# A change to a kernel

A Trainium2 kernel in Tile. Each change is traced through the code before it is run; then its result is given, and at the end why.

## The reference

~~~python
import math
import jax, jax.numpy as jnp
from jax import lax
import numpy as np
D_MODEL = 1024
BATCH = 1
SEQ = 4096
DEPTH = 1
D_MIX = D_MODEL
D_POOL = D_MIX // 2
D_CONV = D_MIX - D_POOL
POOL_WINDOWS = (2, 4, 8, 16)
N_POOL_GROUPS = len(POOL_WINDOWS)
POOL_GROUP_W = D_POOL // N_POOL_GROUPS
CONV_WIDTH = 31
N_CONV_GROUPS = 8
LN_EPS = 1e-5
DEEPNORM_ALPHA = (2.0 * DEPTH) ** 0.25
DEEPNORM_BETA = (8.0 * DEPTH) ** -0.25
IN_SPLITS = (D_POOL, D_POOL, 2 * D_CONV, D_CONV)
D_IN = sum(IN_SPLITS)
kernel_name = "hybrid_pool_conformer_conv_adaln_deepnorm"
def layer_norm(x, eps=LN_EPS):
    x32 = x.astype(jnp.float32)
    mu = jnp.mean(x32, axis=-1, keepdims=True)
    var = jnp.mean(jnp.square(x32 - mu), axis=-1, keepdims=True)
    return ((x32 - mu) * lax.rsqrt(var + eps)).astype(x.dtype)
def causal_multiscale_pool(u):
    b, s, _ = u.shape
    ug = u.reshape(b, s, N_POOL_GROUPS, POOL_GROUP_W).astype(jnp.float32)
    cs = jnp.cumsum(ug, axis=1)
    t = jnp.arange(1, s + 1, dtype=jnp.float32)
    outs = []
    for g, w in enumerate(POOL_WINDOWS):
        cg = cs[:, :, g]
        lagged = jnp.pad(cg[:, :-w], ((0, 0), (w, 0), (0, 0)))
        count = jnp.minimum(t, float(w))[:, None]
        outs.append((cg - lagged) / count)
    pooled = jnp.stack(outs, axis=2)
    return (pooled - ug).astype(u.dtype)
def causal_depthwise_conv(v, w_dw, b_dw):
    y = lax.conv_general_dilated(
        v, w_dw,
        window_strides=(1,),
        padding=[(CONV_WIDTH - 1, 0)],
        dimension_numbers=("NWC", "WIO", "NWC"),
        feature_group_count=v.shape[-1],
    )
    return y + b_dw
def setup_inputs(seed: int = 0) -> dict:
    key = jax.random.key(seed)
    ks = jax.random.split(key, 20)
    f32 = jnp.float32
    nrm = lambda k, shape, s: (jax.random.normal(k, shape, f32) * s)
    inputs = {
        "x": nrm(ks[0], (BATCH, SEQ, D_MODEL), 1.0),
        "c": nrm(ks[1], (BATCH, D_MODEL), 1.0),
        "w_ada": nrm(ks[2], (D_MODEL, 3 * D_MODEL), 0.5 * D_MODEL ** -0.5),
        "b_ada": nrm(ks[3], (3 * D_MODEL,), 0.01),
        "w_in": nrm(ks[4], (D_MODEL, D_IN), D_MODEL ** -0.5),
        "b_in": nrm(ks[5], (D_IN,), 0.01),
        "w_pool": nrm(ks[6], (N_POOL_GROUPS, POOL_GROUP_W, POOL_GROUP_W), DEEPNORM_BETA * POOL_GROUP_W ** -0.5),
        "b_pool": nrm(ks[7], (N_POOL_GROUPS, POOL_GROUP_W), 0.01),
        "ls_pool": 1.0 + nrm(ks[8], (D_POOL,), 0.02),
        "w_dw": nrm(ks[9], (CONV_WIDTH, 1, D_CONV), CONV_WIDTH ** -0.5),
        "b_dw": nrm(ks[10], (D_CONV,), 0.01),
        "ln_conv_g": 1.0 + nrm(ks[11], (D_CONV,), 0.02),
        "ln_conv_b": nrm(ks[12], (D_CONV,), 0.01),
        "w_pw": nrm(ks[13], (D_CONV, D_CONV), DEEPNORM_BETA * D_CONV ** -0.5),
        "b_pw": nrm(ks[14], (D_CONV,), 0.01),
        "w_out": nrm(ks[15], (D_MIX, D_MODEL), DEEPNORM_BETA * D_MIX ** -0.5),
        "b_out": nrm(ks[16], (D_MODEL,), 0.01),
        "ln_post_g": 1.0 + nrm(ks[17], (D_MODEL,), 0.02),
        "ln_post_b": nrm(ks[18], (D_MODEL,), 0.01),
    }
    return inputs
def reference(x, c, w_ada, b_ada, w_in, b_in, w_pool, b_pool, ls_pool, w_dw, b_dw,
              ln_conv_g, ln_conv_b, w_pw, b_pw, w_out, b_out, ln_post_g, ln_post_b):
    for _ in range(DEPTH):
        mod = jax.nn.silu(c) @ w_ada + b_ada
        shift, scale, gate = jnp.split(mod, 3, axis=-1)
        h = layer_norm(x) * (1.0 + scale[:, None, :]) + shift[:, None, :]
        proj = h @ w_in + b_in
        o1 = IN_SPLITS[0]
        o2 = o1 + IN_SPLITS[1]
        o3 = o2 + IN_SPLITS[2]
        u_a, z_a, glu_b, z_b = proj[..., :o1], proj[..., o1:o2], proj[..., o2:o3], proj[..., o3:]
        pooled = causal_multiscale_pool(u_a)
        y_a = jnp.einsum("bsgc,gcd->bsgd", pooled, w_pool) + b_pool
        y_a = y_a.reshape(y_a.shape[0], y_a.shape[1], D_POOL) * ls_pool * jax.nn.silu(z_a)
        v = glu_b[..., :D_CONV] * jax.nn.sigmoid(glu_b[..., D_CONV:])
        v = causal_depthwise_conv(v, w_dw, b_dw)
        v = jax.nn.silu(layer_norm(v) * ln_conv_g + ln_conv_b)
        y_b = (v @ w_pw + b_pw) * jax.nn.silu(z_b)
        y = jnp.concatenate([y_a, y_b], axis=-1) @ w_out + b_out
        x = layer_norm(DEEPNORM_ALPHA * x + gate[:, None, :] * y) * ln_post_g + ln_post_b
    return x
_first_inputs = setup_inputs
def setup_inputs(seed=0):
    import zlib
    import numpy as np
    out = dict(_first_inputs(seed))
    spreads = {}
    factors = {'b_ada': 8.0,
     'b_in': 8.0,
     'b_pool': 8.0,
     'ls_pool': 8.0,
     'b_dw': 8.0,
     'ln_conv_g': 8.0,
     'ln_conv_b': 8.0,
     'b_pw': 8.0,
     'b_out': 8.0,
     'ln_post_g': 2.875,
     'ln_post_b': 5.805}
    for name, (base, spread) in spreads.items():
        noise = np.random.default_rng([zlib.crc32(name.encode()), seed]).standard_normal(out[name].shape)
        drawn = base * np.exp(spread * noise) if base else spread * noise
        out[name] = __import__('jax').numpy.asarray(drawn.astype(out[name].dtype))
    for name, factor in factors.items():
        out[name] = (out[name] * factor).astype(out[name].dtype)
    return out
_narrow_inputs = setup_inputs
def setup_inputs(seed=0):
    out = dict(_narrow_inputs(seed))
    wider = {'ls_pool': 10.66,
     'ln_conv_g': 12.0,
     'ln_conv_b': 12.0,
     'b_pw': 12.0,
     'b_out': 3.46,
     'ln_post_g': 3.25,
     'ln_post_b': 3.23}
    for name, times in wider.items():
        mean = out[name].mean()
        out[name] = (mean + times * (out[name] - mean)).astype(out[name].dtype)
    return out
_drawn_inputs = setup_inputs
def setup_inputs(seed=0):
    import zlib
    import numpy as np
    out = dict(_drawn_inputs(seed))
    spreads = {}
    factors = {}
    for name, (base, spread) in spreads.items():
        noise = np.random.default_rng([zlib.crc32(name.encode()), seed]).standard_normal(out[name].shape)
        drawn = base * np.exp(spread * noise) if base else spread * noise
        out[name] = __import__('jax').numpy.asarray(drawn.astype(out[name].dtype))
    for name, factor in factors.items():
        out[name] = (out[name] * factor).astype(out[name].dtype)
    return out
~~~

## The kernel

This version passes the check below. Parts that the changes do not touch are left out, as marked.

~~~python
import math
from contextlib import ExitStack
import concourse.bass as bass
import concourse.tile as tile
from concourse import mybir
from concourse.masks import make_identity
from concourse._compat import with_exitstack
F32 = mybir.dt.float32
F32R = mybir.dt.float32r
BF16 = mybir.dt.bfloat16
AF = mybir.ActivationFunctionType
ALU = mybir.AluOpType
PSUM = bass.MemoryType.PSUM
DRAM = bass.MemoryType.DRAM
P = 128
S = 4096
D = 1024
DH = 512
T = 512
NSB = S // T
TT = T // P
# ... lines 22 to 42 stand in the diff
    wp = pool("wp")
    xp = pool("xp")
    st = pool("st")
    psa = pool("psa", space=PSUM)
    dr = pool("dr", space=DRAM)
    s2 = pool("s2")
    ident = cst.tile([P, P], F32, name="ident")
    make_identity(nc, ident)
    ones = cst.tile([P, P], F32, name="ones")
# ... lines 52 to 62 stand in the diff
    def acc_bank(name):
        return psa.tile([P, 512], F32, tag="acc", bufs=4, name=name)
    def tp_bank(name):
        return psa.tile([P, 512], F32, tag="tpb", bufs=2, name=name)
    def s2_bank(name):
        return psa.tile([P, 512], F32, tag="s2b", bufs=2, name=name)
    def after(inst, other, sync=False):
# ... lines 70 to 83 stand in the diff
                       ("ls", ls_pool, 4), ("b_dw", b_dw, 4), ("lncg", ln_conv_g, 4),
                       ("lncb", ln_conv_b, 4), ("b_pw", b_pw, 4)):
        view = src if nm == "b_pool" else src.rearrange("(r p) -> r p", p=P)
        nc.scalar.dma_start(vrows[r0 : r0 + n, :], view)
        col[nm] = r0
        r0 += n
    NV = r0
    vps = tp_bank("vps")
# ... lines 92 to 103 stand in the diff
        for kt in range(KT):
            wt = wraw(f"wag_{kt}")
            nc.sync.dma_start(wt, w_ada[kt * P : (kt + 1) * P, 2 * D : 3 * D])
            if kt == 0:
                nc.vector.tensor_scalar(acc, wt, sc[:, 0:1], None, op0=ALU.mult)
            else:
                nc.vector.scalar_tensor_tensor(acc, wt, sc[:, kt : kt + 1], acc, op0=ALU.mult, op1=ALU.add)
    def wada_block(b):
        tiles = []
        for q in range(4):
            if b == 0:
                wt = wp.tile([P, 2, 2, 2 * P], F32, tag=("whi", "wlo")[q % 2], bufs=10, name=f"wa{b}_{q}")
# ... lines 116 to 122 stand in the diff
                                        part * D + b * 256 : part * D + (b + 1) * 256].rearrange(
                                            "(k p) n -> p k n", p=P))
# ... lines 125 to 131 stand in the diff
            if kt == 0:
                nc.vector.tensor_scalar(acc, src, sc[:, 0:1], None, op0=ALU.mult)
            else:
                last = nc.vector.scalar_tensor_tensor(acc, src, sc[:, kt : kt + 1], acc,
                                                      op0=ALU.mult, op1=ALU.add)
        ps = tp_bank(f"mod{b}")
        for i in range(2):
            for j in range(2):
                nc.tensor.matmul(ps[:, 2 * i + j : 2 * i + j + 1], acc[:, 1 - i, j * P : (j + 1) * P],
                                 ones[:, 0:1], start=True, stop=True)
        k0 = 2 * b
        nc.vector.scalar_tensor_tensor(s1[:, k0 : k0 + 2], ps[:, 0:2], 1.0, vec("b_ada", 8 + k0, 2),
                                       op0=ALU.add, op1=ALU.add)
        nc.vector.tensor_tensor(shc[:, k0 : k0 + 2], ps[:, 2:4], vec("b_ada", k0, 2), op=ALU.add)
        nc.vector.tensor_scalar(shn[:, k0 : k0 + 2], shc[:, k0 : k0 + 2], -1.0, None, op0=ALU.mult)
        return last
    def split(hi, lo, src, eng=nc.vector):
        nc.scalar.copy(hi, src)
        eng.tensor_tensor(lo, src, hi.bitcast(F32), op=ALU.subtract)
    def wslot(name):
        return (wp.tile([P, D], F32R, tag="whi", bufs=10, name=f"{name}h"),
                wp.tile([P, D], F32R, tag="wlo", bufs=10, name=f"{name}l"))
    def wraw(name):
# ... lines 155 to 161 stand in the diff
                          w_in[:, n0 * P : (n0 + 1) * P].rearrange("(k p) n -> p k n", p=P))
        return raw
    def win_chunk(n0, eng=nc.vector):
        raw = load_win(n0)
        hi, lo = wslot(f"w{n0}")
        split(hi, lo, raw, eng)
        return hi, lo
    def rstd_from(ve, rs, nmean):
        nc.gpsimd.tensor_tensor(rs[:, 0:1], ve, mhalf[:, 0:1], op=ALU.pow)
        nc.vector.tensor_tensor(rs[:, 1:2], nmean, rs[:, 0:1], op=ALU.mult)
    def stats_dve(src, n, pre, i):
        nh = n // 512
        bs = st.tile([P, nh, 6], F32, tag=f"{pre}bs", bufs=4, name=f"{pre}bs{i}")
        for h in range(nh):
            nc.vector.bn_stats(bs[:, h, :], src[:, h * 512 : (h + 1) * 512])
        mv = st.tile([P, 2], F32, tag=f"{pre}mv", bufs=4, name=f"{pre}mv{i}")
        nc.vector.bn_aggr(mv, bs)
        ve = st.tile([P, 2], F32, tag=f"{pre}ve", bufs=4, name=f"{pre}ve{i}")
        nc.vector.tensor_scalar(ve[:, 0:1], mv[:, 1:2], EPS, None, op0=ALU.add)
        nc.vector.tensor_scalar(ve[:, 1:2], mv[:, 0:1], -1.0, None, op0=ALU.mult)
        rs = st.tile([P, 2], F32, tag=f"{pre}rs", bufs=4, name=f"{pre}rs{i}")
        rstd_from(ve[:, 0:1], rs, ve[:, 1:2])
        return rs
# ... lines 185 to 194 stand in the diff
    shc = cst.tile([P, KT], F32, name="shc")
    shn = cst.tile([P, KT], F32, name="shn")
    gate_bc = cst.tile([P, D], F32, tag="gate", name="gate_bc")
    gbo = cst.tile([P, D], F32, name="gbo")
    bpl = cst.tile([P, MC], F32, name="bpl")
    bu = cst.tile([P, MC], F32, name="bu")
    W = {}
    ph_ctx = ExitStack()
# ... lines 203 to 226 stand in the diff
    def norm_T(sb, bc, k):
        z = ph.tile([P, 2, T], F32, tag="tm", bufs=5, name=f"xk{sb}_{k}")
        nc.sync.dma_start(z, x_t[k * P : (k + 2) * P, sb * T : (sb + 1) * T].rearrange("(k p) s -> p k s", p=P))
        nc.vector.tensor_tensor(z, z, bc[:, 0:1, :].to_broadcast([P, 2, T]), op=ALU.add)
        for j in range(2):
            nc.vector.scalar_tensor_tensor(z[:, j, :], z[:, j, :], s1[:, k + j : k + j + 1], bc[:, 1, :],
                                           op0=ALU.mult, op1=ALU.mult)
        return [z[:, 0, :], z[:, 1, :]]
    def mod_xT(sb, zs, k0):
        xT = []
        for j, z in enumerate(zs):
            k = k0 + j
            h2 = x2_tile(f"x2_{sb}_{k}")
            nc.scalar.activation(h2[:, 0, :], z, AF.Identity, bias=shc[:, k : k + 1])
            nc.vector.scalar_tensor_tensor(h2[:, 1, :], z, shc[:, k : k + 1], h2[:, 0, :].bitcast(F32),
                                           op0=ALU.add, op1=ALU.subtract)
            nc.sync.dma_start(xD[k][sb], h2.bitcast(F32))
            xT.append((h2[:, 0, :], h2[:, 1, :]))
        return xT
    def x2_tile(name):
        return xp.tile([P, 2, T], F32R, tag="x2", bufs=12, name=name)
    def make_xT(sb, tiles, ks):
        xT = []
        for k in ks:
            pb = tp_bank(f"xt{sb}_{k}")
            for t in range(TT):
                transpose(pb[:, t * P : (t + 1) * P], tiles[t][:, k * P : (k + 1) * P])
            h2 = x2_tile(f"x2_{sb}_{k}")
            nc.scalar.activation(h2[:, 0, :], pb, AF.Identity, bias=shc[:, k : k + 1], scale=s1[:, k : k + 1])
            hs = ph.tile([P, T], F32, tag="sg", bufs=2, name=f"hs{sb}_{k}")
# ... lines 257 to 264 stand in the diff
        xT = []
        for k in range(KT):
            h2 = x2_tile(f"x2r_{sb}_{k}")
            nc.gpsimd.dma_start(h2, xD[k][sb].bitcast(F32R))
            xT.append((h2[:, 0, :], h2[:, 1, :]))
        return xT
    def mm3(ps, W, kt, X, first, last):
        a = kt * P
        wh, wl = W[0][:, a : a + P], W[1][:, a : a + P]
        nc.tensor.matmul(ps, wh, X[0], start=first, stop=False)
        nc.tensor.matmul(ps, wh, X[1], start=False, stop=False)
        nc.tensor.matmul(ps, wl, X[0], start=False, stop=last)
    def inproj(xT, Ws, name, bank=acc_bank):
# ... lines 278 to 282 left out
    def fold_u(g, wpl):
# ... lines 284 to 286 left out
        for hb in range(2):
            pb = s2_bank(f"fv{g}_{hb}")
# ... lines 289 to 294 left out
        pb = s2_bank(f"bu{g}")
        nc.tensor.matmul(pb[:, 0:1], wpl[:, g, :], vec("b_in", g), start=True, stop=True)
        nc.scalar.copy(bu[:, g : g + 1], pb[:, 0:1])
    def u_chunk(g):
        raw = wraw(f"wru{g}")
        nc.sync.dma_start(raw, uD[g])
        hi, lo = wslot(f"wu{g}")
        split(hi, lo, raw)
        return hi, lo
    xt_next = [load_x(t) for t in range(TT)]
    for t in range(TT):
        rs = stats_dve(xt_next[t], D, "x", t)
        nc.scalar.activation(xt_next[t], xt_next[t], AF.Identity, bias=rs[:, 1:2], scale=rs[:, 0:1])
# ... lines 308 to 312 left out
    xT = []
    for b in range(4):
        if b < 3:
            wad.append(wada_block(b + 1))
            load_pair(1 + b)
        last = mod_block(b, wad[b])
        xT += make_xT(0, xt_next, range(2 * b, 2 * b + 2))
    for m in range(2):
        W[16 + m] = win_chunk(16 + m, nc.gpsimd)
    for k in range(KT):
        for i in range(2):
# ... lines 324 to 345 stand in the diff
            sg = ph.tile([P, T], F32, tag="sg", bufs=2, name=f"sg{sb}_{m}")
# ... lines 347 to 366 stand in the diff
            nc.sync.dma_start(wpl, w_pool.rearrange("g c d -> c g d"))
            nc.sync.dma_start(lsb[:, :DH], ls_pool.partition_broadcast(P))
            nc.vector.tensor_tensor(wpl, wpl, lsb[:, :DH].rearrange("p (g d) -> p g d", g=MC), op=ALU.mult)
            nc.vector.tensor_tensor(bpl, vec("b_pool", 0, 4), vec("ls", 0, 4), op=ALU.mult)
            for g in range(MC):
                fold_u(g, wpl)
        if sb == 1:
            mod_gate(gbo)
            gb = wraw("gb")
            nc.sync.dma_start(gb, b_ada[2 * D : 3 * D].partition_broadcast(P))
            for h in range(2):
                sl = slice(h * 512, (h + 1) * 512)
                gp = tp_bank(f"gp{h}")
                nc.tensor.matmul(gp, ones, gbo[:, sl], start=True, stop=True)
                nc.vector.tensor_tensor(gate_bc[:, sl], gp, gb[:, sl], op=ALU.add)
# ... lines 382 to 387 stand in the diff
        W[4 + g] = win_chunk(4 + g)
        W[g] = u_chunk(g)
    for n0 in (18, 19):
        W[n0] = win_chunk(n0)
    uh = [None] * MC
    for sb in range(NSB):
        xT = reload_xT(sb)
        for g, w in enumerate(WINDOWS):
            (pz,) = inproj(xT, (W[4 + g],), f"p2z_{sb}_{g}")
# ... lines 397 to 490 stand in the diff
        raw = wraw(f"pwr{q}")
        nc.sync.dma_start(raw.rearrange("p (k n) -> p k n", k=2),
                          w_pw[q * 256 : (q + 1) * 256, :].rearrange("(k p) n -> p k n", p=P))
        hi, lo = wslot(f"wpw{q}")
        split(hi, lo, raw)
        Wpw.append((hi, lo))
    def prep(sb):
# ... lines 498 to 514 stand in the diff
            pb = tp_bank(f"pw{sb}_{m}")
            for k in range(MC):
                a = (k % 2) * DH + m * P
                wh, wl = Wpw[k // 2][0][:, a : a + P], Wpw[k // 2][1][:, a : a + P]
# ... lines 519 to 534 stand in the diff
        for hs in ((0,), (1,)) if fin else ((0, 1),):
            for k in range(KT):
                yh, yl = ys[k][:, 0, t * P : (t + 1) * P], ys[k][:, 1, t * P : (t + 1) * P]
                for lhs, wi, last in ((yh, 0, False), (yh, 1, False), (yl, 0, k == KT - 1)):
                    for h in hs:
                        mm = nc.tensor.matmul(po[h], lhs, Wo[k][wi][:, h * 512 : (h + 1) * 512],
                                              start=(k == 0 and wi == 0 and lhs is yh), stop=last)
                if k == 0 and hs[0] == 0:
                    after(xg, mm)
# ... lines 544 to 554 left out
        else:
            sm = st.tile([P, 3], F32, tag="osm", bufs=4, name=f"osm{i}")
            for h, sl in enumerate(halves):
                nc.vector.scalar_tensor_tensor(r[:, sl], po[h], 1.0, r[:, sl], op0=ALU.mult, op1=ALU.add,
                                               accum_out=sm[:, h : h + 1])
            nc.vector.tensor_scalar(sm[:, 2:3], sm[:, 0:1], sm[:, 1:2], -1.0 / D, op0=ALU.add, op1=ALU.mult)
            jk = junk(f"ojk{i}")
            ss = st.tile([P, 1], F32, tag="oss", bufs=4, name=f"oss{i}")
            nc.scalar.activation(jk, r, AF.Square, bias=sm[:, 2:3], accum_out=ss)
            ve = st.tile([P, 1], F32, tag="ove", bufs=4, name=f"ove{i}")
            nc.vector.tensor_scalar(ve, ss, 1.0 / D, EPS, op0=ALU.mult, op1=ALU.add)
            mean, sub = sm[:, 2:3], ALU.add
            halves = [slice(0, D)]
        rs = st.tile([P, 1], F32, tag="ors", bufs=4, name=f"ors{i}")
        nc.gpsimd.tensor_tensor(rs, ve, mhalf[:, 0:1], op=ALU.pow)
# ... lines 570 to 583 stand in the diff
        raw = wraw(f"wor{k}")
        nc.sync.dma_start(raw, w_out[k * P : (k + 1) * P, :])
        nc.vector.tensor_tensor(raw, raw, gate_bc, op=ALU.mult)
        hi, lo = wslot(f"wo{k}")
        split(hi, lo, raw)
        Wo.append((hi, lo))
    g_bc = cst.tile([P, D], F32, tag="gate", name="g_bc")
    nc.sync.dma_start(g_bc, ln_post_g.partition_broadcast(P))
    b_bc = ph.tile([P, D], F32, name="b_bc", bufs=1)
    nc.sync.dma_start(b_bc, ln_post_b.partition_broadcast(P))
    for sb in range(NSB):
        vs, ys = stage[sb]
        pw_stage(sb, vs, ys)
        if sb + 1 < NSB:
# ... lines 598 to 611 stand in the diff
def kernel(**inputs):
    import numpy as _np
    import concourse.bacc as _bacc
    import concourse.tile as _tile
    from concourse import mybir as _mybir
    from concourse.bass_utils import run_bass_kernel_spmd as _run
# ... lines 618 to 624 stand in the diff
        arrays[f"in_{name}_dram"] = a
        args.append(nc.dram_tensor(f"in_{name}_dram", a.shape, _mybir.dt.from_np(a.dtype), kind="ExternalInput").ap())
    for i, (shape, dtype) in enumerate(_OUTS):
        dt = _mybir.dt.from_np(_np.dtype(dtype))
        args.append(nc.dram_tensor(f"out_{i}_dram", shape, dt, kind="ExternalOutput").ap())
    with _tile.TileContext(nc, schedule_with_timeline_sim=True) as tc:
# ... lines 631 to 634 left out
~~~

## The check

Each version is built for the chip and then run in the instruction-level simulator with its race detector on. The run must end, and the outputs must be finite and agree with the reference within bounds. A version can fail by a data race, a semaphore race, a deadlock, NaN or inf, wrong values, a read of memory that it has not written, or a refusal by the build. The simulator fills memory that was never written with NaN and refuses most reads of bytes that still belong to an earlier tile. Tile gives a tile its slot at its first write; tiles of one tag take their slots in the order in which the code first writes them, while other ready work may be reordered; a deadlock over slots is found when the kernel is built.

## Change 1, to the kernel above

~~~diff
--- before.py
+++ after.py
@@ -22,21 +22,24 @@
 KT = D // P
 MC = DH // P
 CW = 31
-HALO = CW - 1
+HQ = (CW - 1) // 2
+TH = T // 2
 WINDOWS = (2, 4, 8, 16)
-UH = 16
+UH = 8
 EPS = 1e-5
-BLOCKS = ((0, 1), (1, 2), (3, 2), (5, 2))
-LATE = 7
-LAG = -1
-LAID = (1, 2, 3, 4, 5, 6, 7)
+BLOCKS = ((0, 1), (1, 2), (3, 2), (5, 1))
+EARLY = 4
+PERSB = (1, 1, 1, 1, 0, 0, 0, 0)
 ALPHA = 2.0 ** 0.25
 @with_exitstack
 def tile_layer(ctx, tc, x, x_t, w_in_t, c, w_ada, b_ada, w_in, b_in, w_pool, b_pool, ls_pool, w_dw, b_dw,
                ln_conv_g, ln_conv_b, w_pw, b_pw, w_out, b_out, ln_post_g, ln_post_b, out):
     nc = tc.nc
-    xf = x.rearrange("b s d -> (b s) d")
-    of = out.rearrange("b s d -> (b s) d")
+    xv = x.rearrange("b (s i two) d -> (b s) two i d", i=TH, two=2)
+    ov = out.rearrange("b (s i two) d -> (b s) two i d", i=TH, two=2)
+    def tok(view, i):
+        sb, t = i // TT, i % TT
+        return view[sb, t // 2, (t % 2) * P : (t % 2 + 1) * P, :]
     def pool(name, bufs=1, **kw):
         return ctx.enter_context(tc.tile_pool(name=name, bufs=bufs, **kw))
     cst = pool("cst")
@@ -52,11 +55,11 @@
     nc.vector.memset(ones, 1.0)
     mhalf = cst.tile([P, 4], F32, name="mhalf")
     nc.vector.memset(mhalf, -0.5)
-    corr = cst.tile([P, 4, 16], F32, name="corr")
+    corr = cst.tile([P, 4, 2, UH], F32, name="corr")
     nc.gpsimd.memset(corr, 1.0)
     for g, w in enumerate(WINDOWS):
         for t in range(w - 1):
-            nc.gpsimd.memset(corr[:, g, t : t + 1], float(w) / (t + 1))
+            nc.gpsimd.memset(corr[:, g, t % 2, t // 2 : t // 2 + 1], float(w) / (t + 1))
     def transpose(out_ap, in_ap):
         n = in_ap.shape[0]
         return nc.tensor.transpose(out_ap, in_ap, ident[:n, :n])
@@ -70,14 +73,14 @@
         tc.add_manual_dep(inst.ins, other.ins.name,
                           mybir.DependencyInfo(mybir.DependencyClass.Sync if sync else mybir.DependencyClass.NoSync, mybir.DependencyReason.DATA),
                           reason="issue order")
-    crow = st.tile([P, P], F32, tag="rows", bufs=1, name="crow")
+    crow = s2.tile([P, P], F32, tag="cto", bufs=2, name="crow", padded_shape=[P, T])
     nc.sync.dma_start(crow[:8, :], c.rearrange("b (r p) -> (b r) p", p=P))
     cps = tp_bank("cps")
     transpose(cps[:, :8], crow[:8, :])
     sc = cst.tile([P, 8], F32, name="sc")
     nc.scalar.activation(sc, cps[:, :8], AF.Sigmoid)
     nc.vector.tensor_tensor(sc, sc, cps[:, :8], op=ALU.mult)
-    vrows = st.tile([P, P], F32, tag="rows2", bufs=1, name="vrows")
+    vrows = s2.tile([P, P], F32, tag="cto", bufs=2, name="vrows", padded_shape=[P, T])
     col = {}
     r0 = 0
     for nm, src, n in (("b_ada", b_ada, 24), ("b_in", b_in, 20), ("b_pool", b_pool, 4),
@@ -92,12 +95,16 @@
     transpose(vps[:, :NV], vrows[:NV, :])
     cols = cst.tile([P, NV], F32, name="cols")
     nc.vector.tensor_copy(cols, vps[:, :NV])
-    wrows = st.tile([P, P], F32, tag="rows", bufs=1, name="wrows")
+    wrows = s2.tile([P, P], F32, tag="cto", bufs=2, name="wrows", padded_shape=[P, T])
     nc.scalar.dma_start(wrows[: CW * MC, :], w_dw.rearrange("j o (m p) -> (j o m) p", p=P))
     wps = tp_bank("wps")
     transpose(wps[:, : CW * MC], wrows[: CW * MC, :])
     wdw = cst.tile([P, CW * MC], F32, name="wdw")
     nc.vector.tensor_copy(wdw, wps[:, : CW * MC])
+    wsum = cst.tile([P, HQ + 1, MC], F32, name="wsum")
+    wd3 = wdw.rearrange("p (j m) -> p j m", m=MC)
+    nc.vector.tensor_tensor(wsum[:, :HQ, :], wd3[:, 0 : CW - 1 : 2, :], wd3[:, 1:CW:2, :], op=ALU.add)
+    nc.vector.tensor_copy(wsum[:, HQ, :], wd3[:, CW - 1, :])
     def vec(nm, i=0, n=1):
         return cols[:, col[nm] + i : col[nm] + i + n]
     def mod_gate(acc):
@@ -116,7 +123,8 @@
             elif b == 1:
                 wt = xp.tile([P, 2, 2, 2 * P], F32, tag="x2", bufs=12, name=f"wa{b}_{q}")
             else:
-                wt = s2.tile([P, 2, 2, 2 * P], F32, tag="ca", bufs=6, name=f"wa{b}_{q}")
+                wt = s2.tile([P, 2, 2, 2 * P], F32, tag="ca", bufs=6, name=f"wa{b}_{q}",
+                             padded_shape=[P, 2, 2, HQ // 2 + 2 * P + 1])
             for part in range(2):
                 nc.sync.dma_start(wt[:, :, part, :],
                                   w_ada[q * 256 : (q + 1) * 256,
@@ -125,7 +133,7 @@
             tiles.append(wt)
         return tiles
     def mod_block(b, wts):
-        acc = s2.tile([P, 2, 2 * P], F32, tag="cn", bufs=4, name=f"macc_{b}")
+        acc = s2.tile([P, 2, 2 * P], F32, tag="bc", bufs=2, name=f"macc_{b}", padded_shape=[P, 2, DH])
         last = None
         for kt in range(KT):
             src = wts[kt // 2][:, kt % 2]
@@ -155,7 +163,7 @@
         return st.tile([P, D], F32, tag="wraw", bufs=2, name=name)
     def load_win(n0):
         if n0 in (9, 13):
-            raw = s2.tile([P, D], F32, tag="cv", bufs=2, name=f"wr{n0}", padded_shape=[P, HALO + 2 * T])
+            raw = s2.tile([P, D], F32, tag="cv", bufs=2, name=f"wr{n0}", padded_shape=[P, 2 * (HQ + T + 1)])
         else:
             raw = wraw(f"wr{n0}")
         nc.sync.dma_start(raw.rearrange("p (k n) -> p k n", k=KT),
@@ -185,10 +193,11 @@
     def junk(name):
         return ph.tile([P, D], BF16, tag="hs", bufs=2 if "x" in name else 1, name=name)
     xD = [[dr.tile([P, 2, T], F32, name=f"xD{k}_{sb}") for sb in range(NSB)] for k in range(KT)]
-    vD = [[dr.tile([P, T], F32, name=f"vD{m}_{sb}") for sb in range(NSB)] for m in range(MC)]
-    tD = [[dr.tile([P, T], F32, name=f"tD{m}_{sb}") for sb in range(NSB)] for m in range(MC)]
-    zD = [[dr.tile([P, T], F32, name=f"zD{m}_{sb}") for sb in range(NSB)] for m in range(MC)]
-    yD = [[dr.tile([P, T], F32, name=f"yD{m}_{sb}") for sb in range(NSB)] for m in range(MC)]
+    vD = [[dr.tile([P, 2, TH], F32, name=f"vD{m}_{sb}") for sb in range(NSB)] for m in range(MC)]
+    tD = [[dr.tile([P, 2, TH], F32, name=f"tD{m}_{sb}") for sb in range(NSB)] for m in range(MC)]
+    zD = [[dr.tile([P, 2, T], F32, name=f"zD{q}_{sb}") for sb in range(NSB)] for q in range(2)]
+    yD = [[dr.tile([P, 2, T], F32, name=f"yD{q}_{sb}") for sb in range(NSB)] for q in range(2)]
+    cD = [dr.tile([4 * TT, P], F32, name=f"cD{sb}") for sb in range(NSB)]
     rD = [dr.tile([8, P], F32, name=f"rD{sb}") for sb in range(NSB)]
     uD = [dr.tile([P, D], F32, name=f"uD{g}") for g in range(MC)]
     s1 = cst.tile([P, KT], F32, name="s1")
@@ -203,24 +212,28 @@
     ph = ph_ctx.enter_context(tc.tile_pool(name="ph1", bufs=1, reuse_waits="tile"))
     def load_x(i):
         xt = ph.tile([P, D], F32, tag="tm", bufs=5, name=f"x{i}")
-        nc.sync.dma_start(xt, xf[i * P : (i + 1) * P, :])
+        nc.sync.dma_start(xt, tok(xv, i))
         return xt
+    def col_stats(src, n, nmean, rstd, name):
+        sm = st.tile([P, 3], F32, tag="sm", bufs=4, name=f"sm{name}")
+        nc.scalar.activation(src, src, AF.Identity, accum_out=sm[:, 0:1])
+        nc.vector.tensor_scalar(nmean, sm[:, 0:1], -1.0 / n, None, op0=ALU.mult)
+        nc.scalar.activation(src, src, AF.Square, bias=nmean, accum_out=sm[:, 1:2])
+        nc.vector.tensor_scalar(sm[:, 2:3], sm[:, 1:2], 1.0 / n, EPS, op0=ALU.mult, op1=ALU.add)
+        nc.gpsimd.tensor_tensor(rstd, sm[:, 2:3], mhalf[:, 0:1], op=ALU.pow)
+    def to_rows(pb, cs, dst, name):
+        n = cs.shape[1]
+        transpose(pb[:n, :P], cs)
+        rows = st.tile([n, P], F32, tag="rows8", bufs=2, name=f"rows{name}", padded_shape=[4 * TT, P])
+        nc.scalar.copy(rows, pb[:n, :P])
+        nc.sync.dma_start(dst, rows)
     def row_stats(sb):
-        cs = st.tile([P, 8], F32, tag="xcs", bufs=2, name=f"xcs{sb}")
+        cs = st.tile([P, 8], F32, tag="cs", bufs=2, name=f"xcs{sb}")
         for t in range(TT):
             i = sb * TT + t
             xt = load_x(i)
-            sm = st.tile([P, 3], F32, tag="xsm", bufs=4, name=f"xsm{i}")
-            nc.scalar.activation(xt, xt, AF.Identity, accum_out=sm[:, 0:1])
-            nc.vector.tensor_scalar(cs[:, t : t + 1], sm[:, 0:1], -1.0 / D, None, op0=ALU.mult)
-            nc.scalar.activation(xt, xt, AF.Square, bias=cs[:, t : t + 1], accum_out=sm[:, 1:2])
-            nc.vector.tensor_scalar(sm[:, 2:3], sm[:, 1:2], 1.0 / D, EPS, op0=ALU.mult, op1=ALU.add)
-            nc.gpsimd.tensor_tensor(cs[:, 4 + t : 5 + t], sm[:, 2:3], mhalf[:, 0:1], op=ALU.pow)
-        pb = tp_bank(f"xcp{sb}")
-        transpose(pb[:8, :P], cs)
-        rows = st.tile([8, P], F32, tag="xrows", bufs=2, name=f"xrows{sb}")
-        nc.scalar.copy(rows, pb[:8, :P])
-        nc.sync.dma_start(rD[sb], rows)
+            col_stats(xt, D, cs[:, t : t + 1], cs[:, 4 + t : 5 + t], f"x{i}")
+        to_rows(tp_bank(f"xcp{sb}"), cs, rD[sb], f"x{sb}")
         bc = ph.tile([P, 2, T], F32, tag="tm", bufs=5, name=f"xbc{sb}")
         nc.sync.dma_start(bc, rD[sb].rearrange("(a t) p -> a (t p)", a=2).partition_broadcast(P))
         return bc
@@ -257,8 +270,6 @@
             nc.scalar.activation(hs, h2[:, 0, :].bitcast(F32), AF.Identity, bias=shn[:, k : k + 1])
             nc.vector.scalar_tensor_tensor(h2[:, 1, :], pb, s1[:, k : k + 1], hs,
                                            op0=ALU.mult, op1=ALU.subtract)
-            if sb > 0:
-                nc.sync.dma_start(xD[k][sb], h2.bitcast(F32))
             xT.append((h2[:, 0, :], h2[:, 1, :]))
         return xT
     def reload_xT(sb):
@@ -324,22 +335,8 @@
             after(nc.sync.dma_start(xD[k][0][:, i, :], xT[k][i].bitcast(F32)), last, True)
     for sb in range(NSB):
         if sb + 1 < NSB:
-            laid = sb + 1 in LAID
-            if laid:
-                bc = row_stats(sb + 1)
-                zs = norm_T(sb + 1, bc, 0) + norm_T(sb + 1, bc, 2)
-            else:
-                xt_next = [load_x((sb + 1) * TT + t) for t in range(TT)]
-                for t in range(TT):
-                    i = (sb + 1) * TT + t
-                    sm = st.tile([P, 6], F32, tag="xsm", bufs=4, name=f"xsm{i}")
-                    jk = [ph.tile([P, D], BF16, tag="v", bufs=2, name=f"xj{i}_{q}") for q in range(2)]
-                    nc.scalar.activation(jk[0], xt_next[t], AF.Identity, accum_out=sm[:, 0:1])
-                    nc.vector.tensor_scalar(sm[:, 1:2], sm[:, 0:1], -1.0 / D, None, op0=ALU.mult)
-                    nc.scalar.activation(jk[1], xt_next[t], AF.Square, bias=sm[:, 1:2], accum_out=sm[:, 2:3])
-                    nc.vector.tensor_scalar(sm[:, 3:4], sm[:, 2:3], 1.0 / D, EPS, op0=ALU.mult, op1=ALU.add)
-                    rstd_from(sm[:, 3:4], sm[:, 4:6], sm[:, 1:2])
-                    nc.scalar.activation(xt_next[t], xt_next[t], AF.Identity, bias=sm[:, 5:6], scale=sm[:, 4:5])
+            bc = row_stats(sb + 1)
+            zs = norm_T(sb + 1, bc, 0) + norm_T(sb + 1, bc, 2)
         for m in range(MC):
             pa, pg = inproj(xT, (W[8 + m], W[12 + m]), f"p1_{sb}_{m}",
                             s2_bank if sb == 0 and m == 2 else acc_bank)
@@ -347,20 +344,17 @@
             nc.scalar.activation(sg, pg, AF.Sigmoid, bias=vec("b_in", 12 + m))
             v = ph.tile([P, T], F32, tag="v", bufs=2, name=f"v{sb}_{m}")
             nc.vector.scalar_tensor_tensor(v, pa, vec("b_in", 8 + m), sg, op0=ALU.add, op1=ALU.mult)
-            nc.sync.dma_start(vD[m][sb], v)
+            nc.sync.dma_start(vD[m][sb].rearrange("p two i -> p (two i)"), v)
         if sb + 1 < NSB:
-            if laid:
-                xT_next = mod_xT(sb + 1, zs, 0)
-                zs = norm_T(sb + 1, bc, 4) + norm_T(sb + 1, bc, 6)
-            else:
-                xT_next = make_xT(sb + 1, xt_next, range(4))
+            xT_next = mod_xT(sb + 1, zs, 0)
+            zs = norm_T(sb + 1, bc, 4) + norm_T(sb + 1, bc, 6)
         for m in range(2):
             (pz,) = inproj(xT, (W[16 + m],), f"p1z_{sb}_{m}")
             sg = ph.tile([P, T], F32, tag="sg", bufs=2, name=f"sgz{sb}_{m}")
             nc.scalar.activation(sg, pz, AF.Silu, bias=vec("b_in", 16 + m))
-            nc.sync.dma_start(zD[m][sb], sg)
+            nc.sync.dma_start(zD[0][sb][:, m, :], sg)
         if sb + 1 < NSB:
-            xT = xT_next + (mod_xT(sb + 1, zs, 4) if laid else make_xT(sb + 1, xt_next, range(4, KT)))
+            xT = xT_next + mod_xT(sb + 1, zs, 4)
         if sb == 0:
             wpl = s2.tile([P, MC, P], F32, tag="cto", bufs=2, name="wpl")
             lsb = wraw("lsb")
@@ -382,6 +376,7 @@
             nc.sync.dma_start(gbo, b_out.partition_broadcast(P))
             nc.vector.tensor_tensor(gbo, gbo, gate_bc, op=ALU.mult)
     ph_ctx.close()
+    lt = pool("lt", reuse_waits="tile")
     ph_ctx = ExitStack()
     ph = ph_ctx.enter_context(tc.tile_pool(name="ph2", bufs=1, reuse_waits="tile"))
     for g in range(MC):
@@ -397,94 +392,129 @@
             sz = ph.tile([P, T], F32, tag="sz", bufs=3, name=f"sz{sb}_{g}")
             nc.scalar.activation(sz, pz, AF.Silu, bias=vec("b_in", 4 + g))
             (pu,) = inproj(xT, (W[g],), f"p2u_{sb}_{g}")
-            u = ph.tile([P, UH + T], F32, tag="u", bufs=3, name=f"u{sb}_{g}")
+            u = ph.tile([P, 2, UH + TH], F32, tag="u", bufs=3, name=f"u{sb}_{g}")
             if sb == 0:
-                nc.vector.memset(u[:, :UH], 0.0)
+                nc.vector.memset(u[:, :, :UH], 0.0)
             else:
-                nc.scalar.copy(u[:, :UH], uh[g])
-            nc.scalar.activation(u[:, UH:], pu, AF.Identity, bias=bu[:, g : g + 1])
+                nc.scalar.copy(u[:, :, :UH], uh[g])
+            nc.scalar.activation(u[:, :, UH:], pu.rearrange("p (two i) -> p two i", two=2), AF.Identity,
+                                 bias=bu[:, g : g + 1])
             if sb + 1 < NSB:
-                uh[g] = st.tile([P, UH], F32, tag=f"uh{g}", bufs=2, name=f"uh{sb}_{g}")
-                nc.scalar.copy(uh[g], u[:, T:])
-            cur, d = u, 1
-            while d < w:
-                nx = ph.tile([P, UH + T], F32, tag="us", bufs=2, name=f"us{sb}_{g}_{d}")
-                lo = UH - w + 2 * d
-                nc.vector.tensor_tensor(nx[:, lo:], cur[:, lo:], cur[:, lo - d : UH + T - d], op=ALU.add)
-                cur, d = nx, 2 * d
+                uh[g] = st.tile([P, 2, UH], F32, tag=f"uh{g}", bufs=2, name=f"uh{sb}_{g}")
+                nc.scalar.copy(uh[g], u[:, :, TH:])
+            los = [UH]
+            while 2 ** len(los) < w:
+                los.insert(0, los[0] - w // 2 ** (len(los) + 1))
+            cur = u
+            for e, lo in enumerate(los):
+                nx = ph.tile([P, 2, UH + TH], F32, tag="us", bufs=2, name=f"us{sb}_{g}_{e}")
+                if e == 0:
+                    nc.vector.tensor_tensor(nx[:, 0, lo:], u[:, 0, lo:], u[:, 1, lo - 1 : UH + TH - 1], op=ALU.add)
+                    nc.vector.tensor_tensor(nx[:, 1, lo:], u[:, 1, lo:], u[:, 0, lo:], op=ALU.add)
+                else:
+                    d = 2 ** (e - 1)
+                    nc.vector.tensor_tensor(nx[:, :, lo:], cur[:, :, lo:], cur[:, :, lo - d : UH + TH - d],
+                                            op=ALU.add)
+                cur = nx
             if sb == 0:
-                nc.vector.tensor_tensor(cur[:, UH : UH + 16], cur[:, UH : UH + 16], corr[:, g, :], op=ALU.mult)
+                nc.vector.tensor_tensor(cur[:, :, UH : 2 * UH], cur[:, :, UH : 2 * UH], corr[:, g], op=ALU.mult)
             p = ph.tile([P, T], F32, tag="pp", bufs=2, name=f"pp{sb}_{g}")
-            nc.vector.scalar_tensor_tensor(p, cur[:, UH:], 1.0 / w, u[:, UH:], op0=ALU.mult, op1=ALU.subtract)
+            nc.vector.scalar_tensor_tensor(p.rearrange("p (two i) -> p two i", two=2), cur[:, :, UH:], 1.0 / w,
+                                           u[:, :, UH:], op0=ALU.mult, op1=ALU.subtract)
             nc.vector.scalar_tensor_tensor(p, p, bpl[:, g : g + 1], sz, op0=ALU.add, op1=ALU.mult)
-            nc.sync.dma_start(yD[g][sb], p)
+            nc.sync.dma_start(yD[g // 2][sb][:, g % 2, :], p)
         for m in range(2, 4):
             (pz,) = inproj(xT, (W[16 + m],), f"p2b_{sb}_{m}")
             sz = ph.tile([P, T], F32, tag="sz", bufs=3, name=f"szb{sb}_{m}")
             nc.scalar.activation(sz, pz, AF.Silu, bias=vec("b_in", 16 + m))
-            nc.sync.dma_start(zD[m][sb], sz)
+            nc.sync.dma_start(zD[1][sb][:, m - 2, :], sz)
     ph_ctx.close()
-    def conv(b, m, s0, n, v, a):
-        N = n * T
+    def conv(m, s0, n, v, tmp, a):
+        N = n * TH
         if s0 == 0:
-            nc.vector.memset(v[:, :HALO], 0.0)
+            nc.vector.memset(v[:, :, :HQ], 0.0)
         else:
-            nc.sync.dma_start(v[:, :HALO], vD[m][s0 - 1][:, T - HALO :])
+            nc.sync.dma_start(v[:, :, :HQ], vD[m][s0 - 1][:, :, TH - HQ :])
         for i in range(n):
-            nc.sync.dma_start(v[:, HALO + i * T : HALO + (i + 1) * T], vD[m][s0 + i])
-        taps = [nc.vector.tensor_scalar(a, v[:, 0:N], wdw[:, m : m + 1], vec("b_dw", m),
-                                        op0=ALU.mult, op1=ALU.add)]
-        for j in range(1, CW):
-            taps.append(nc.vector.scalar_tensor_tensor(a, v[:, j : j + N], wdw[:, j * MC + m : j * MC + m + 1], a,
-                                                       op0=ALU.mult, op1=ALU.add))
-        return a, taps
-    def conv_ln(b, s0, n, ac, taps, cn_tile, cto_tile):
-        for i in range(n):
-            ns = []
-            for t in range(TT):
-                q = i * TT + t
-                pb = s2_bank(f"cl{b}_{q}")
-                for m in range(MC):
-                    ins = transpose(pb[:, m * P : (m + 1) * P], ac[m][:, q * P : (q + 1) * P])
-                    if m == 0 and taps is not None and LAG >= 0:
-                        after(ins, taps[min(CW - 1, LAG + q)])
-                nt = cn_tile(b, q)
-                sm = st.tile([P, 6], F32, tag="csm", bufs=4, name=f"csm{b}_{q}")
-                nc.scalar.activation(nt, pb, AF.Identity, accum_out=sm[:, 0:1])
-                nc.vector.tensor_scalar(sm[:, 1:2], sm[:, 0:1], -1.0 / DH, None, op0=ALU.mult)
-                nc.scalar.activation(nt, pb, AF.Square, bias=sm[:, 1:2], accum_out=sm[:, 2:3])
-                nc.vector.tensor_scalar(sm[:, 3:4], sm[:, 2:3], 1.0 / DH, EPS, op0=ALU.mult, op1=ALU.add)
-                rstd_from(sm[:, 3:4], sm[:, 4:6], sm[:, 1:2])
-                nc.scalar.activation(nt, pb, AF.Identity, bias=sm[:, 5:6], scale=sm[:, 4:5])
-                ns.append(nt)
+            nc.sync.dma_start(v[:, :, HQ + i * TH : HQ + (i + 1) * TH], vD[m][s0 + i])
+        nc.vector.memset(v[:, 0, HQ + N : HQ + N + 1], 0.0)
+        ev, od = v[:, 0, :], v[:, 1, :]
+        sm, fe = tmp[:, : N + HQ], tmp[:, N + HQ : 2 * N + HQ + 1]
+        fo, fs = a[:, 0, :], a[:, 1, :]
+        nc.vector.tensor_tensor(sm, od[:, : N + HQ], ev[:, 1 : N + HQ + 1], op=ALU.add)
+        def tap(dst, src, wt, first):
+            if first:
+                nc.vector.tensor_scalar(dst, src, wt, None, op0=ALU.mult)
+            else:
+                nc.vector.scalar_tensor_tensor(dst, src, wt, dst, op0=ALU.mult, op1=ALU.add)
+        for q in range(HQ + 1):
+            tap(fe, ev[:, q : q + N + 1], wd3[:, 2 * q, m : m + 1], q == 0)
+            if q < HQ:
+                tap(fo, od[:, q : q + N], wd3[:, 2 * q + 1, m : m + 1], q == 0)
+            tap(fs, sm[:, q : q + N], wsum[:, q, m : m + 1], q == 0)
+        bias = vec("b_dw", m)
+        nc.vector.scalar_tensor_tensor(fs, fs, bias, fe[:, 1:], op0=ALU.add, op1=ALU.subtract)
+        nc.vector.tensor_tensor(fs, fs, fo, op=ALU.subtract)
+        nc.vector.scalar_tensor_tensor(fo, fe[:, :N], bias, fo, op0=ALU.add, op1=ALU.add)
+    def conv_ln(s0, n, ac):
+        nq = n * TT
+        cs = st.tile([P, 2 * nq], F32, tag="ccs", bufs=2, name=f"ccs{s0}", padded_shape=[P, 4 * TT])
+        for q in range(nq):
+            pb = s2_bank(f"cl{s0}_{q}")
             for m in range(MC):
-                pb = s2_bank(f"ct{b}_{i}_{m}")
-                for t in range(TT):
-                    ins = transpose(pb[:, t * P : (t + 1) * P], ns[t][:, m * P : (m + 1) * P])
-                    if t == 0 and taps is not None and LAG >= 0:
-                        after(ins, taps[min(CW - 1, LAG + 4 * i + 8)])
-                to = cto_tile(f"cto{b}_{i}_{m}")
-                nc.scalar.activation(to, pb, AF.Identity, bias=vec("lncb", m), scale=vec("lncg", m))
-                nc.sync.dma_start(tD[m][s0 + i], to)
-    def cn_s2(b, q):
-        return s2.tile([P, DH], F32, tag="cn", bufs=4, name=f"cn{b}_{q}")
-    def cto_s2(name):
-        return s2.tile([P, T], F32, tag="cto", bufs=2, name=name)
+                transpose(pb[:, m * P : (m + 1) * P], ac[m][:, q * P : (q + 1) * P])
+            col_stats(pb, DH, cs[:, q : q + 1], cs[:, nq + q : nq + q + 1], f"c{s0}_{q}")
+        bcs = []
+        to_rows(s2_bank(f"ccp{s0}"), cs, cD[s0][: 2 * nq, :], f"c{s0}")
+        for j in range(2):
+            bc = s2.tile([P, n * T], F32, tag="bc", bufs=2, name=f"cbc{s0}_{j}", padded_shape=[P, D])
+            nc.sync.dma_start(bc, cD[s0][j * nq : (j + 1) * nq, :].rearrange("q p -> (q p)").partition_broadcast(P))
+            bcs.append(bc)
+        for m in range(MC):
+            nc.vector.tensor_tensor(ac[m], ac[m], bcs[0], op=ALU.add)
+            nc.vector.scalar_tensor_tensor(ac[m], ac[m], vec("lncg", m), bcs[1], op0=ALU.mult, op1=ALU.mult)
+            for i in range(n):
+                nc.sync.dma_start(tD[m][s0 + i], ac[m].rearrange("p (two i) -> p two i", two=2)[:, :, i * TH : (i + 1) * TH])
     pend = None
-    for b, (s0, n) in enumerate(BLOCKS):
+    for s0, n in BLOCKS:
         ac = []
         for m in range(MC):
-            v = s2.tile([P, HALO + n * T], F32, tag="cv", bufs=2, name=f"cv{b}_{m}",
-                        padded_shape=[P, HALO + 2 * T])
-            a = s2.tile([P, n * T], F32, tag="ca", bufs=6, name=f"ca{b}_{m}", padded_shape=[P, D])
-            a, taps = conv(b, m, s0, n, v, a)
+            v = s2.tile([P, 2, HQ + n * TH + 1], F32, tag="cv", bufs=2, name=f"cv{s0}_{m}",
+                        padded_shape=[P, 2, HQ + T + 1])
+            a = s2.tile([P, n * T], F32, tag="ca", bufs=6, name=f"ca{s0}_{m}", padded_shape=[P, 2 * (HQ + T + 1)])
+            tmp = s2.tile([P, 2 * n * TH + HQ + 1], F32, tag="ca", bufs=6, name=f"cx{s0}_{m}",
+                          padded_shape=[P, 2 * (HQ + T + 1)])
+            conv(m, s0, n, v, tmp, a.rearrange("p (two i) -> p two i", two=2))
             ac.append(a)
             if m == 0 and pend is not None:
                 with tc.high_priority():
-                    conv_ln(b - 1, *BLOCKS[b - 1], pend, taps, cn_s2, cto_s2)
-        pend = ac
+                    conv_ln(*pend)
+        pend = (s0, n, ac)
     with tc.high_priority():
-        conv_ln(len(BLOCKS) - 1, *BLOCKS[-1], pend, None, cn_s2, cto_s2)
+        conv_ln(*pend)
+    def late_unit(sb, m, acs):
+        if m % 2 == 0:
+            shape, padded = [P, 2 * T], [P, 2 * (HQ + T + 1)]
+            if sb == 6:
+                pair = lt.tile(shape, F32, tag="la", bufs=2, name=f"la{sb}_{m}")
+            else:
+                pair = s2.tile(shape, F32, tag="cv", bufs=2, name=f"la{sb}_{m}", padded_shape=padded)
+            acs += [pair[:, :T], pair[:, T:]]
+        if sb == 6:
+            v = s2.tile([P, 2 * (HQ + TH + 1)], F32, tag="cv", bufs=2, name=f"lv{sb}_{m}",
+                        padded_shape=[P, 2 * (HQ + T + 1)])
+            tmp = s2.tile([P, 2 * TH + HQ + 1], F32, tag="ca", bufs=6, name=f"lx{sb}_{m}",
+                          padded_shape=[P, 2 * (HQ + T + 1)])
+        else:
+            v = wraw(f"lv{sb}_{m}")[:, : 2 * (HQ + TH + 1)]
+            tmp = wraw(f"lx{sb}_{m}")[:, : 2 * TH + HQ + 1]
+        conv(m, sb, 1, v.rearrange("p (two i) -> p two i", two=2), tmp,
+             acs[m].rearrange("p (two i) -> p two i", two=2))
+    late = {6: [], 7: []}
+    units = [(sb, m) for sb in (6, 7) for m in range(MC)]
+    for _ in range(EARLY):
+        sb, m = units.pop(0)
+        late_unit(sb, m, late[sb])
     ph = pool("ph3", reuse_waits="tile")
     Wpw = []
     for q in range(2):
@@ -498,17 +528,18 @@
         vs, ys = [], []
         for m in range(MC):
             tt_ = s2.tile([P, T], F32, tag="cto", bufs=2, name=f"t{sb}_{m}")
-            nc.sync.dma_start(tt_, tD[m][sb])
-            nc.scalar.activation(tt_, tt_, AF.Silu)
-            h2 = s2.tile([P, 2, T], F32R, tag="ca", bufs=6, name=f"vp{sb}_{m}")
+            nc.sync.dma_start(tt_, tD[m][sb].rearrange("p two i -> p (two i)"))
+            nc.scalar.activation(tt_, tt_, AF.Silu, bias=vec("lncb", m))
+            h2 = s2.tile([P, 2, T], F32R, tag="ca", bufs=6, name=f"vp{sb}_{m}", padded_shape=[P, 2, HQ + T + 1])
             split(h2[:, 0, :], h2[:, 1, :], tt_)
             vs.append(h2)
-        for m in range(MC):
-            ya = s2.tile([P, T], F32, tag="cn", bufs=4, name=f"ya{sb}_{m}")
-            nc.sync.dma_start(ya, yD[m][sb])
-            h2 = x2_tile(f"ya{sb}_{m}")
-            split(h2[:, 0, :], h2[:, 1, :], ya)
-            ys.append(h2)
+        for q in range(2):
+            ya = s2.tile([P, 2, T], F32, tag="bc", bufs=2, name=f"ya{sb}_{q}")
+            nc.sync.dma_start(ya, yD[q][sb])
+            for j in range(2):
+                h2 = x2_tile(f"ya{sb}_{2 * q + j}")
+                split(h2[:, 0, :], h2[:, 1, :], ya[:, j, :])
+                ys.append(h2)
         return vs, ys
     def pw_stage(sb, vs, ys):
         for m in range(MC):
@@ -519,16 +550,18 @@
                 nc.tensor.matmul(pb, wh, vs[k][:, 0, :], start=(k == 0), stop=False)
                 nc.tensor.matmul(pb, wh, vs[k][:, 1, :], start=False, stop=False)
                 nc.tensor.matmul(pb, wl, vs[k][:, 0, :], start=False, stop=(k == MC - 1))
-            z = s2.tile([P, T], F32, tag="cn", bufs=4, name=f"z{sb}_{m}")
-            nc.sync.dma_start(z, zD[m][sb])
+            if m % 2 == 0:
+                zp = s2.tile([P, 2, T], F32, tag="bc", bufs=2, name=f"z{sb}_{m}")
+                nc.sync.dma_start(zp, zD[m // 2][sb])
+            z = zp[:, m % 2, :]
             nc.vector.scalar_tensor_tensor(z, pb, vec("b_pw", m), z, op0=ALU.add, op1=ALU.mult)
             h2 = x2_tile(f"yb{sb}_{m}")
             split(h2[:, 0, :], h2[:, 1, :], z)
             ys.append(h2)
     def out_tile(sb, t, ys):
         i = sb * TT + t
-        r = ph.tile([P, D], F32, tag="r", bufs=4, name=f"r{i}")
-        nc.sync.dma_start(r, xf[i * P : (i + 1) * P, :])
+        r = ph.tile([P, D], F32, tag="r", bufs=3, name=f"r{i}")
+        nc.sync.dma_start(r, tok(xv, i))
         xg = nc.vector.scalar_tensor_tensor(r, r, ALPHA, gbo, op0=ALU.mult, op1=ALU.add)
         po = [acc_bank(f"po{i}_{h}") for h in range(2)]
         fin = i == NSB * TT - 1
@@ -570,14 +603,7 @@
         for sl in halves:
             nc.vector.scalar_tensor_tensor(r[:, sl], r[:, sl], mean, g_bc[:, sl], op0=sub, op1=ALU.mult)
             nc.vector.scalar_tensor_tensor(r[:, sl], r[:, sl], rs, b_bc[:, sl], op0=ALU.mult, op1=ALU.add)
-            nc.sync.dma_start(of[i * P : (i + 1) * P, sl], r[:, sl])
-    late, cns = [], []
-    def cn_late(b, q):
-        if q % 2 == 0:
-            cns.append(wraw(f"cn{b}_{q}"))
-        return cns[-1][:, (q % 2) * DH : (q % 2 + 1) * DH]
-    def cto_late(name):
-        return s2.tile([P, T], F32, tag="cto", bufs=2, name=name)
+            nc.sync.dma_start(tok(ov, i)[:, sl], r[:, sl])
     stage = {0: prep(0)}
     Wo = []
     for k in range(KT):
@@ -598,14 +624,12 @@
             stage[sb + 1] = prep(sb + 1)
         for t in range(TT):
             out_tile(sb, t, ys)
-        if sb < MC:
-            if sb % 2 == 0:
-                pair = s2.tile([P, 2, T], F32, tag="cv", bufs=2, name=f"la{sb}", padded_shape=[P, 2, 527])
-            v = wraw(f"lv{sb}")[:, : HALO + T]
-            conv("l", sb, LATE, 1, v, pair[:, sb % 2])
-            late.append(pair[:, sb % 2])
-        if sb == MC:
-            conv_ln("l", LATE, 1, late, None, cn_late, cto_late)
+        for _ in range(PERSB[sb]):
+            if units:
+                q, m = units.pop(0)
+                late_unit(q, m, late[q])
+                if m == MC - 1:
+                    conv_ln(q, 1, late[q])
 _INS = ['x', 'x_t', 'w_in_t', 'c', 'w_ada', 'b_ada', 'w_in', 'b_in', 'w_pool', 'b_pool', 'ls_pool', 'w_dw', 'b_dw',
         'ln_conv_g', 'ln_conv_b', 'w_pw', 'b_pw', 'w_out', 'b_out', 'ln_post_g', 'ln_post_b']
 _OUTS = [((1, 4096, 1024), 'float32')]
@@ -618,7 +642,7 @@
     nc = _bacc.Bacc("TRN2", target_bir_lowering=False, num_devices=1, dynamic_dma_scratch_size=1024)
     arrays, args = {}, []
     laid = dict(inputs)
-    laid["x_t"] = inputs["x"][0].T
+    laid["x_t"] = inputs["x"].reshape(8, 256, 2, 1024).transpose(3, 0, 2, 1).reshape(1024, 4096)
     laid["w_in_t"] = inputs["w_in"][:, :512].T
     for name in _INS:
         a = _np.ascontiguousarray(laid[name])
~~~

### Trace

1. Hunks in order.
- Constants: `HQ`=15, `TH`=256, `UH`=8, `BLOCKS` ends at (5,1), `EARLY`=4; `tok` views tokens as even/odd halves of each 512 block.
- `corr` becomes [P,4,2,8]; `crow`, `vrows`, `wrows` move to tag "cto" (bufs 2); new `wsum`.
- `wa` tiles of tag "ca" padded to [P,2,2,264]; `macc` moves to tag "bc"; "cv" padded to 1056.
- DRAM tiles `vD`, `tD`, `zD`, `yD` reshaped; new `cD`.
- `col_stats` and `to_rows` factored out; dead `LAID` branches removed.
- New pool `lt`; pooling rewritten for the split layout.
- `conv` rewritten with three half filters and a `tmp` tile of tag "ca"; `conv_ln` now normalises in place.
- `late_unit` for blocks 6 and 7; tile `h2` of tag "ca" in `prep`; `ya` and `zp` in "bc"; "r" bufs 4 to 3; `conv_ln(q, 1, late[q])` in the last loop; host layout of `x_t`.

2. Layout. `xv` has shape [8,2,256,D]; `tok` with t=3 gives parity 1, i 128..255, which is column 384..511 of the block. `x_t` is ordered (d, s, two, i), the same column order. Loads, stores and `x_t` agree.

3. Does `col_stats` damage live data? It writes `src` in place: Identity, then Square. In `row_stats` the `xt` tile is not read afterwards, because `norm_T` reloads from `x_t`. In `conv_ln` `src` is `pb`, a fp32 PSUM bank holding a transposed copy; the Trainium skill's page "PSUM — Partial Sum Buffer" allows ScalarE 4-byte writes there. `ac[m]` itself is untouched. The removed `if sb > 0` DMA never ran, since `make_xT` is called only with sb=0.

4. Pooling. For w=16, `los` grows from [8] to [4,8], [2,4,8], [1,2,4,8]. Level 0 writes from 1 and reads `u[:,1,0:]`; level 1 (d=1) writes from 2 and reads from 1; level 2 (d=2) reads from 2; level 3 (d=4) writes from 8 and reads from 4. For w=8 the list is [5,6,8], for w=4 [7,8], for w=2 [8]; each read starts at the previous `lo`. Even pair sum is ev[i]+od[i-1], odd is od[i]+ev[i]. `corr[:, g, t%2, t//2]` matches `cur[:, :, 8:16]`. The pooling arithmetic is right.

5. Convolution arithmetic. With ev[k]=token 2(k-15) and od[k]=token 2(k-15)+1, the even output is fe[i]+fo[i]. fs[i] = sum of (od[i+q]+ev[i+q+1])(w[2q]+w[2q+1]); subtracting fe[i+1] and fo[i] leaves w[2q]od[i+q]+w[2q+1]ev[i+q+1], the odd output. For q=15 `wsum` is w[30], and the term ev[i+16] cancels. The highest index, `HQ+N` of `ev`, is set by `nc.vector.memset(v[:, 0, HQ + N : HQ + N + 1], 0.0)`. `tmp` needs 2N+16 columns and has 2N+16. `lncb` moves to the Silu bias in `prep`, applied once.

6. Slots of "ca" (6) in the block loop. Does `tmp` exhaust them? First writes go `cx` (the `sm` add and `fe`), then `ca`. Block 0 leaves four `a` tiles live; each `cx` is released when its conv ends. Block 1, m=0 takes `cx` as the fifth and `a` as the sixth. `conv_ln(*pend)` then needs only "s2b", "ccs", "sm", "rows8" and "bc" slots, and frees the four. The peak is exactly 6 with nothing circular.

7. The early units. `units = [(sb, m) for sb in (6, 7) for m in range(MC)]` and `EARLY`=4, so the loop pops (6,0), (6,1), (6,2), (6,3). Its body is only `late_unit(sb, m, late[sb])`. Outputs sit in two `lt` tiles of tag "la". Each unit's `conv` reads `vD[m][5]` and `vD[m][6]`, both written in phase 1. No `conv_ln` call appears in this loop.

8. The last loop. `PERSB` = (1,1,1,1,0,0,0,0), and `units` now holds the four entries with q=7.
- sb=0 pops (7,0), sb=1 pops (7,1), sb=2 pops (7,2): `m == MC - 1` is false.
- sb=3 pops (7,3): `conv_ln(7, 1, late[7])` runs and writes `tD[m][7]`.
- sb=4..7 pop nothing.
`conv_ln(6, 1, late[6])` is never reached, because (6,3) was consumed in step 7.

9. Who writes `tD[m][6]`? The only writer is `nc.sync.dma_start(tD[m][s0 + i], ...)` in `conv_ln`. Calls: (0,1) writes 0; (1,2) writes 1 and 2; (3,2) writes 3 and 4; (5,1) writes 5, where the old (5,2) also wrote 6; (7,1) writes 7. Index 6 is missing. At sb=5, `stage[sb + 1] = prep(sb + 1)` executes `nc.sync.dma_start(tt_, tD[m][6].rearrange(...))` for m=0..3. These read DRAM tiles with no write anywhere in the program, on every schedule.

10. What follows from that read? How the builder treats a tile that is only read is something the Trainium skill does not say. If the run proceeds, the DMA takes unwritten bytes, NaN under the simulator's fill, into `tt_`, then Silu, `vs`, the `pw` matmuls and 512 output rows (tokens 3072..3583). The first event in that chain is the read itself.

11. Remaining slots. "la" tiles of block 6 are written and `fs`/`fo` read within `conv`, then released without a consumer. For block 7, the two pair tiles take both "cv" slots after the `lv6_*` tiles end, and `v` and `tmp` take the two "wraw" slots. `late_unit(7,0)` comes after the `Wo` loop, so those slots are free. "bc": `ya` pairs are released after their splits, `zp` after two splits; the x2 tiles peak at 8 for the current block plus 4 for the next, 12, as before. `cbc7_0` and `cbc7_1` are both live, 2 of 2, after `prep(4)`'s `ya` tiles finish. Those need x2 slots freed by `out_tile(2, ...)`, which precedes them. No cycle is seen.

12. "cto" in the prologue: `wrows` waits for `crow`, released after its transpose; `wpl` waits for `vrows`. `macc_b` in "bc" is released after four matmuls. These waits resolve.

13. Space. "ca" grows by 6×128 bytes, `lt` adds 8 KiB, "bc" is 8 KiB replacing 8 KiB of "cn", "r" drops 4 KiB, "rows"/"rows2" drop 1 KiB. Several pool contents are left out, so the total cannot be formed; `lt` opens after `ph1` closes.

14. Weighing. The arithmetic, layouts and slot counts close. One fault is certain on every schedule: `tD[m][6]` is read in `prep(6)` and never written, because the `EARLY` loop omits `conv_ln` for block 6. A space refusal or a builder complaint about an unwritten tile is possible but not shown by the printed lines. NaN in the output would come only after the read. The forecast is a read of never-written memory.

Verdict before the run: it reads memory that it has not written, or goes out of bounds (chance of passing: 3 in 100).

### Result

The version produced NaN or inf.

~~~text
NonfiniteError: tD0_6_243 has 65536 nan elements, 100%
~~~

## Trying a fix

Steps 7 to 9 found it: the `EARLY` loop pops (6,3) without `conv_ln`. `tD0_6_243` begins with the name of `tD[0][6]`, and its 65536 NaN elements are 128 × 2 × 256, the whole tile. A repair must normalise and store block 6 before `prep(6)`, best where its last unit is computed.

~~~diff
--- before.py
+++ after.py
@@ -516,4 +516,6 @@
         sb, m = units.pop(0)
         late_unit(sb, m, late[sb])
+        if m == MC - 1:
+            conv_ln(sb, 1, late[sb])
     ph = pool("ph3", reuse_waits="tile")
     Wpw = []
~~~

`conv_ln(6, 1, late[6])` now writes all four `tD[m][6]` tiles before any `prep`, while block 7 keeps its call. The new call adds two "bc" tiles, one "ccs", one "rows8", four "sm" tiles and five "s2b" banks, all in existing slots that earlier calls release, and no space. The "la" tiles live until their stores end and have no later claimant. The remaining risk is a second fault, in values or ordering, that the NaN hid; the traced arithmetic closes, so a pass is likely. Chance of passing: 91 in 100.

The patched version passed the check.

The run confirms that the missing `conv_ln` call for block 6 was the fault, and the check found no second one behind it; the patched version was not run on a chip. The patch cures the fault and keeps the whole change. A smaller `EARLY` with a matching `PERSB` could instead leave (6,3) to the last loop.

## Why change 1 failed

The rule comes from the code: a block's result reaches DRAM only through its finishing call, so every loop that may take a block's last unit has to hold that call, or be followed by it before the block's result is read. Before the change, the entry `(5, 2)` of `BLOCKS` sent block 6 through the ordinary block loop.

A chip would be harmed too (not run): the code never normalises block 6, so tokens 3072 to 3583 would be built from leftover HBM bytes.

The trace in hindsight. Step 9 decided it, on the pop counts of steps 7 and 8; these three hold. Step 14 found the fault but forecast the wrong kind of failure: it expected a report of a read of never-written memory, and the run reported NaN in the unwritten tile.

The results settle two doubts. Step 10 left open how the builder treats a tile that is only read: here, with the DRAM tiles `tD[m][6]`, it built, and the message names one of those tiles, not an output. Step 13 could form no space total because pool contents were left out: the build fit. No slot deadlock arose, as steps 6, 11 and 12 expected, nor did one in the patched version. Its pass also bears out the arithmetic of steps 4 and 5 within the check's bounds.

To carry over. When work units move between two loops and only one loop holds the finishing call (here `conv_ln` under `m == MC - 1`), pop the list by hand and match every index that a later stage reads against the indices that are written.
